# A change to a kernel

A Trainium2 kernel in raw Bass. Each change is traced through the code before it is run; then its result is given, and at the end why.

## The inputs

From the reference program:

~~~python
D_MODEL = 1024
BATCH = 1
SEQ = 512
DEPTH = 1
CHUNK = 64
N_MEM = 256
HEAD_DIM = 64
D_MIX = D_MODEL
FOX_HEADS = D_MIX // 2 // HEAD_DIM
CHK_HEADS = D_MIX // 2 // HEAD_DIM
D_FOX = FOX_HEADS * HEAD_DIM
D_CHK = CHK_HEADS * HEAD_DIM
LEFT_CHUNKS = 8
BAND = (LEFT_CHUNKS + 1) * CHUNK
MAX_REL = 128
N_REL = 2 * MAX_REL + 1
Q_BLOCK = 128
MEM_HEADS = 4
MEM_HEAD_DIM = D_MODEL // MEM_HEADS
D_FF = 4 * D_MODEL
EPS = 1e-6
D_IN = 3 * D_FOX + FOX_HEADS + 3 * D_CHK
DEPTH_2 = 2
N_MIXERS = 2
CONV_WIDTH = 31
HGRN_HEADS = 8
HGRN_DK = D_MODEL // HGRN_HEADS
HGRN_DV = D_MODEL // HGRN_HEADS
FORGET_DIM = HGRN_HEADS * HGRN_DK
D_FF_2 = 4 * D_MODEL
N_CONV_LAYERS = (DEPTH_2 + 1) // 2
N_HGRN_LAYERS = DEPTH_2 // 2
_drawn_inputs = setup_inputs
def setup_inputs(seed=0):
    out = dict(first_inputs(seed))
    for name, value in second_inputs(seed + 1).items():
        if name != "x":
            out[name + "_2"] = value
    return out
def setup_inputs(seed=0):
    import zlib
    import numpy as np
    out = dict(_drawn_inputs(seed))
    spreads = {}
    factors = {'norm1_g_2': 6.932,
     'norm2_g_2': 3.176,
     'ada_b_2': 4.649,
     'conv_dw_b_2': 25.792,
     'conv_ln_g_2': 8.0,
     'conv_ln_b_2': 45.76,
     'hgrn_lb_logits_2': 8.0,
     'hgrn_gn_g_2': 8.0}
    for name, (base, spread) in spreads.items():
        noise = np.random.default_rng([zlib.crc32(name.encode()), seed]).standard_normal(out[name].shape)
        drawn = base * np.exp(spread * noise) if base else spread * noise
        out[name] = __import__('jax').numpy.asarray(drawn.astype(out[name].dtype))
    for name, factor in factors.items():
        out[name] = (out[name] * factor).astype(out[name].dtype)
    return out
~~~

## The kernel

This version passes the check below. Parts that the changes do not touch are left out, as marked.

~~~python
import itertools
from contextlib import ExitStack
import numpy as np
import concourse.bass as bass
from concourse import mybir
F = mybir.dt.float32
FR = mybir.dt.float32r
U32 = mybir.dt.uint32
ALU = mybir.AluOpType
ACT = mybir.ActivationFunctionType
AX = mybir.AxisListType
ADD, MUL, SUB, MAX, MIN = ALU.add, ALU.mult, ALU.subtract, ALU.max, ALU.min
T = 512
KB = 8
EPS = 1e-6
NEG = -1.0e30
NRAW, NSPLIT, NTMP = 2, 3, 5
# ... lines 18 to 25 stand in the diff
for _name, _w in [("mix_pre", 8), ("bf", 1), ("eps", 1), ("mix_out", 8), ("mix_post", 8), ("mem_kv", 8), ("mem_pre", 8), ("mem_post", 8),
                  ("ff_pre", 8), ("ff_post", 8), ("n1", 16), ("n2", 16), ("ada_b", 96), ("dw", 8 * TAPS),
                  ("dw_b", 8), ("ln_g", 8), ("ln_b", 8), ("lbl", 16), ("gn", 8), ("final", 8), ("c", 8)]:
# ... lines 29 to 32 left out
ROOT, SILU, SIGMOID = "natural_log_exp_and_others", "silu_and_others", "sigmoid_and_others"
# ... lines 34 to 36 left out
    def up(self, *key, by=1):
        self.value += by
        self.of[key] = self.value
        return self.sem, by
    def at(self, *key):
        return self.sem, self.of[key] if self.counted else 0
# ... lines 43 to 45 left out
    def wait_ge(self, sem, value):
        if self.e is not None and self.met.get(id(sem), 0) < value:
            self.met[id(sem)] = value
            self.e.wait_ge(sem, value)
# ... lines 50 to 52 left out
    def wait_ge(self, sem, value):
        return self
class Slots:
    def __init__(self, n):
        self.free = [(i, ()) for i in range(n)]
    def get(self):
        return self.free.pop(0)
    def put(self, i, *events):
        self.free.append((i, events))
def run(gen):
    for _ in gen:
        pass
def weave(main, side, ratio, start=0.0):
    acc = start
    for _ in main:
# ... lines 68 to 72 left out
    for _ in side:
# ... lines 74 to 89 left out
def stagger(gens, gap):
    gens, live, more, n = iter(gens), [], True, 0
    while more or live:
        if more and n % gap == 0:
            g = next(gens, None)
            if g is None:
                more = False
# ... lines 97 to 103 left out
def alongside(rounds, work, rates):
    due, left = 0.0, True
    for i, _ in enumerate(rounds):
        due += rates[min(i, len(rates) - 1)]
        while left and due > 0.5:
            size = next(work, None)
            left = size is not None
            due -= size or 0.0
    for _ in work:
        pass
def direct(blk):
# ... lines 115 to 120 stand in the diff
        self.made, self.owed, self.due = 0, [], []
        self.lin, self.obk, self.tmps = Slots(6), Slots(2), Slots(NTMP)
        self.acc, self.nsq, self.tail, self.direct, self.rstd_free = (), 0, None, None, ()
        self.ncol, self.nbusy, self.hidden = 0, 0, None
        self.to_add, self.beside = None, None
        self.build()
# ... lines 127 to 136 stand in the diff
            self.lows()
        return n
# ... lines 139 to 145 stand in the diff
    def paced(self, work):
        for size in work:
# ... lines 148 to 154 left out
    def last_low(self):
# ... lines 156 to 166 stand in the diff
                for j, b in late:
                    self.lin.put(b, *ev(tag, j, b))
                late.clear()
                self.last_low()
        c = 0
# ... lines 172 to 178 stand in the diff
            for m0 in range(0, span, 128 * group):
                parts = []
                for m in range(m0, m0 + 128 * group, 128):
# ... lines 182 to 194 stand in the diff
                if before is not None and len(late) + len(parts) >= hold:
                    before()
                    before = None
                late += [(p["j"], p["b"]) for p in parts]
                if not lag:
                    flush()
                yield width / T
            c += span
        flush()
    def fresh_tm(self, tag, name, k0, c0, src, ev):
        n = self.take(name, k0, c0, 256)
        parts = []
# ... lines 207 to 209 left out
        self.do("lin_tm", n=n, src=src, parts=parts, ks=range(KB))
        self.piece_done[n] = parts[-1]["key"]
        for p in parts:
# ... lines 213 to 261 stand in the diff
            self.do("busy", tag=tag, n=busy, b=b, after=after)
            self.lin.put(b, ("mm", "busy", tag))
            self.acc = (("mm", "busy", tag),)
# ... lines 265 to 267 left out
        s, free = self.tmps.get()
        b, after = self.direct_bank
# ... lines 270 to 282 left out
        w, blk, id_ = 128 * (i + 1), 4 * g + p, (g, p, i)
# ... lines 284 to 288 left out
        wait = []
# ... lines 290 to 304 left out
        wait = []
# ... lines 306 to 308 left out
        for u, free in zip(us, wait):
# ... lines 310 to 352 left out
    def post_pre(self, tag, nxt, src):
# ... lines 354 to 386 left out
        self.rstd_free = (("dve", "post", tag, KB - 1),)
    def x_event(self, tag, j):
# ... lines 389 to 398 stand in the diff
            held = s
        self.do("mod_lo", tag=tag, j=KB - 1, s=held)
        self.tmps.put(held, ("lo", tag, KB - 1))
        self.rstd_free = (("dve", "mod", tag, KB - 1),)
    def ffn(self, tag, w1, r1, w2, r2, src, scaled, ev2):
        def to_hidden(q):
            def ev(t, j, b):
                s, free = self.tmps.get()
                self.do("hidden", tag=tag, lin=t, q=q, j=j, b=b, s=s, after=free, scaled=scaled)
                self.last_low()
                self.hidden = dict(tag=tag, q=q, j=j, s=s)
                if scaled:
                    self.rstd_free = (("dve", "relu", tag, q, j),)
                self.tmps.put(s, ("lo", tag, q, j))
                return (("dve" if scaled else "act", "relu", tag, q, j),)
            return ev
        for q in range(4):
            yield from self.linear((tag, 1, q), w1, r1, 1024 * q, 1024, src, to_hidden(q),
                                   before=(lambda: self.close(tag, 1024)) if scaled and q == 0 else None,
                                   fresh=4 if q == 0 else 0, hold=5)
# ... lines 419 to 430 stand in the diff
        do = self.do
        self.lslots, self.pslots = Slots(6), Slots(4)
        self.ob, self.chead = {}, {}
        self.made = 1
        src = ("h", "mix")
        def first_squares(j):
            for x in (j, j + 1):
                if x < 5:
# ... lines 439 to 445 stand in the diff
                        do("tail", j=x, s=self.tail[0], t=s)
                        self.tmps.put(s, ("dve", "tail", x))
# ... lines 448 to 464 left out
            def ev(t, j, b):
                do("ev_q", lin=t, j=j, b=b, blk=base + j)
                return (("dve", "q", base + j),)
            return ev
        def to_k(base):
            def ev(t, j, b):
                do("ev_k", lin=t, j=j, b=b, blk=base + j)
                self.rstd_free = (("dve", "k", base + j),)
                return (("dve", "k", base + j),)
            return ev
        def to_v(g):
            def ev(t, i, c, b, key):
                do("ev_v", lin=key, g=g, i=i, c=c, b=b)
                return (("act", "v", g, i, c),)
# ... lines 479 to 533 left out
        self.rstd_free = (("dve", "ynorm", KB - 1),)
        def to_block(tag):
            def ev(t, j, b):
                if j == KB - 1:
                    self.square(tag, j, ("bank", b), (("mm", "lin", t, j),), last=True)
                do("ev_block", tag=tag, lin=t, j=j, b=b)
                if j < KB - 1:
                    self.square(tag, j, ("ymix", j), (("act", "y", tag, j),))
                return (("act", "y", tag, j),)
# ... lines 543 to 578 left out
        run(stagger((munit(h, i) for h in range(4) for i in range(4)), 1))
# ... lines 580 to 582 left out
            def ev(t, j, b):
                do("ev_y", q=q, lin=t, j=j, b=b)
                who = "act" if q == 0 else "dve"
                if q == 3:
                    self.square("ff_post", j, ("yff", j), ((who, "y", q, j),), last=j == KB - 1)
                return ((who, "y", q, j),)
# ... lines 589 to 614 left out
        src = ("h", "c1")
# ... lines 616 to 621 left out
            def ev(t, j, b):
                s, free = self.tmps.get()
                do("ev_u", lin=t, b=b, s=s, a=abank[blk], blk=blk, after=free)
                self.tmps.put(s, ("dve", "u", blk))
                return (("act", "sig", blk),)
# ... lines 627 to 670 left out
        for blk in range(KB):
# ... lines 672 to 711 left out
        last = taps_pe(KB - 1)
# ... lines 713 to 717 left out
        db, free = self.lin.get()
# ... lines 719 to 726 left out
        b, after = self.lin.get()
# ... lines 728 to 731 left out
        self.acc = (("mm", "mean"),)
# ... lines 733 to 740 left out
        self.rstd_free = (("dve", "lng", KB - 1),)
# ... lines 742 to 746 left out
        src = ("h", "r1")
# ... lines 748 to 764 left out
                def ev(t, j, b):
                    do("sig_z", lin=t, h=h, d=d, b=b, after=xfree[x])
                    self.after(2, lambda: do("ev_z", h=h, d=d, qs=st["qs"]))
                    if d == 1:
                        def then():
                            (s, free), (keys, kfree) = self.tmps.get(), self.tmps.get()
                            do("keysum", h=h, s=s, after=free)
                            do("gather", h=h, g=1, s=keys, after=kfree)
                            head[h] = (s, st["qs"], keys)
                        self.after(2, then)
                    return (("act", "hf", h, d),)
# ... lines 776 to 781 left out
        ends, gslot, normed = {}, {}, set()
# ... lines 783 to 786 left out
        def sums(h):
            b, free = self.lin.get()
            do("hsum", h=h, b=b, after=free)
            ends[h]["b"] = b
        def end(past):
            h = past["h"]
            do("hnorm", **past)
            self.obk.put(past["o"], ("dve", "ho", h))
            normed.add(h)
            gate_out(h)
        def scan(h):
# ... lines 798 to 805 left out
            for lev in range(8):
# ... lines 807 to 811 left out
                if lev < 5:
                    keys, free = self.tmps.get()
# ... lines 814 to 822 left out
                if past and lev == 1:
                    sums(h - 1)
# ... lines 825 to 831 stand in the diff
                b, free = self.lin.get()
# ... lines 833 to 842 left out
        def to_g(h):
            def ev(t, j, b):
                s, free = self.tmps.get()
                do("sig_g", lin=t, h=h, b=b, s=s, after=free)
                def then():
# ... lines 848 to 856 stand in the diff
            if h + 1 < KB:
                yield from project(h + 1)
            if h in values_at:
                yield from self.linear_tm(("hv", values_at[h]), "hgrn_in", 0, 3072 + 256 * values_at[h], 256, src, to_hv,
                                          keep=True)
            for g in gates_at.get(h, ()):
                yield from self.linear(("hg", g), "hgrn_in", 0, 4096 + 128 * g, 128, src, to_g(g), nc_=128, lag=True,
                                       keep=True)
# ... lines 865 to 868 left out
        for _ in range(12 + lead):
            next(first)
        for h in range(KB - 1):
            size = 12 + (8 if h in values_at else 4 * len(gates_at[h])) - (lead if h == 0 else 0)
            alongside(scan(h), self.paced(beside_scan(h)) if h else first, [size / sum(pace) * p for p in pace])
        last = scan(KB - 1)
        alongside((next(last) for _ in range(7)), self.paced(beside_scan(KB - 1)), [16 / 7.3 * p for p in pace])
        def split(j):
# ... lines 877 to 902 stand in the diff
        def sem(name):
            return ctx.enter_context(nc.semaphore(name))
# ... lines 905 to 919 left out
        s_mm = Flag(sem("s_psum_ready"))
        s_whi, s_wlo, s_wlo_pool = (Flag(sem(f"s_weight_{n}")) for n in ("high", "low", "low_by_pool"))
        s_hi, s_lo = Flag(sem("s_block_high")), Flag(sem("s_block_low"))
        s_act, s_dve, s_pool = Flag(sem("s_act_tile")), Flag(sem("s_dve_tile")), Flag(sem("s_pool_tile"))
        flags = {"mm": s_mm, "act": s_act, "dve": s_dve, "pool": s_pool, "hi": s_hi, "lo": s_lo}
        LANDED = 16
        xT = sb(ctx, "xT", [128, KB, T])
        hH = sb(ctx, "hH", [128, KB, T], FR)
        hL = sb(ctx, "hL", [128, KB, T], FR)
        raw = sb(ctx, "raw", [128, NRAW, 2048])
        wH = sb(ctx, "wH", [128, NSPLIT, 2048], FR)
        wL = sb(ctx, "wL", [128, NSPLIT, 2048], FR)
        tmp = sb(ctx, "tmp", [128, NTMP, T])
        rstd = sb(ctx, "rstd", [128, T])
        nacc = sb(ctx, "nacc", [128, T])
# ... lines 935 to 937 left out
        mod = sb(ctx, "mod", [128, 96])
        modA = sb(ctx, "modA", [128, 32])
        ident, ones = cst[:, 0:128], cst[:, 128:256]
        banks = [ctx.enter_context(nc.psum_tensor(f"bank{i}", [128, T], F)) for i in range(8)]
        def vc(name, j):
            return vec[:, VEC[name] + j:VEC[name] + j + 1]
# ... lines 944 to 952 left out
        with ExitStack() as st:
            st.enter_context(nc.sbuf_tensor("keep", [128, 26, T], F))
# ... lines 955 to 974 left out
            ho = sb(st, "ho", [128, KB, T])
# ... lines 976 to 989 left out
        def block(name, j):
            if name in ("ymix", "bank"):
                return ymix[j] if name == "ymix" else banks[j][:]
            return {"xT": xT, "qk": qk, "yff": yff}[name][:, j, :]
# ... lines 994 to 996 left out
        def low(n):
            return s_wlo_pool if by_pool(n) else s_wlo
# ... lines 999 to 1015 left out
        def modcol(lay, seg, j):
            return mod[:, 48 * lay + 8 * seg + j:48 * lay + 8 * seg + j + 1]
        def modgain(lay, i, j):
            return modA[:, 16 * lay + 8 * i + j:16 * lay + 8 * i + j + 1]
# ... lines 1020 to 1026 left out
        def event(ev):
            if ev[0] == "x":
                return s_x[ev[1]], LANDED
            if ev[0] == "rows":
                return s_rows, LANDED
            return flags[ev[0]].at(*ev[1:])
# ... lines 1033 to 1036 left out
        def levels(h, lev):
# ... lines 1038 to 1042 left out
            low = view(hT, T0, [[512, 2], [2 * g, n]])
# ... lines 1044 to 1047 left out
        def tensor_program(pe):
            mm = pe.e.matmul
            for it in plan.items:
# ... lines 1051 to 1054 left out
                                                          "level8", "hout", "hsum", "square_mm") else ():
                    pe.wait_ge(*event(ev))
# ... lines 1057 to 1066 stand in the diff
                                for ev in p["after"]:
                                    pe.wait_ge(*event(ev))
# ... lines 1069 to 1074 stand in the diff
                            i = mm(out, wL[:, s, m:m + 128], xh[:, k, 0:width], start=False, stop=k == KB - 1)
                            if k == KB - 1:
                                i.then_inc(*s_mm.up(*p["key"]))
# ... lines 1078 to 1108 left out
                elif kind == "close" and it["total"] is not None:
# ... lines 1110 to 1121 stand in the diff
                    m.then_inc(*s_mm.up("busy", it["tag"]))
                elif kind == "square_mm":
                    pe.wait_ge(*s_act.at("sqm", it["tag"], it["j"]))
                    mm(banks[it["b"]][:], ones, tmp[:, it["s"], :], start=it["j"] == 0, stop=it["j"] == KB - 1).then_inc(
# ... lines 1126 to 1275 left out
        def scalar_program(act):
            do = act.e.activation
            held = [None]
            def tables(name):
                if held[0] != name:
                    held[0] = name
                    act.e.preload_act_table_set(name)
# ... lines 1283 to 1287 left out
            for it in plan.items:
# ... lines 1289 to 1304 left out
                elif kind == "split0":
                    j = it["j"]
                    act.wait_ge(s_x[j // 2], LANDED)
# ... lines 1308 to 1317 stand in the diff
                    act.wait_ge(s_vec0, LANDED)
                    do(out, banks[it["b"]][:, 0:4], ACT.Ln, bias=vc("eps", 0), scale=1.0 / 1024).then_inc(
                        *s_act.up("rows", it["tag"]))
# ... lines 1321 to 1327 stand in the diff
                        act.wait_ge(*s_pool.at("bias", (0, 7, 3)))
# ... lines 1329 to 1341 stand in the diff
                    act.wait_ge(*event(plan.x_event(it["tag"], it["j"])))
                    do(tmp[:, it["s"], :], xT[:, it["j"], :], ACT.Square).then_inc(*s_act.up("sqm", it["tag"], it["j"]))
# ... lines 1344 to 1359 left out
                elif kind == "soft_exp":
                    for u in it["us"]:
                        c = u["c"]
                        nm, rs = small[:, c + 1:c + 2], small[:, c + 2:c + 3]
                        L = Lb[:, u["l"], 0:u["w"]]
# ... lines 1365 to 1458 left out
                elif kind == "ada_sum":
# ... lines 1460 to 1465 left out
                    for q in range(4):
                        act.e.dma_start(mod[:, 16 * ch + 4 * q:16 * ch + 4 * q + 4],
                                        view(arow, 0, [[4, 128], [1, 4]], p0=32 * q, parts=1)).then_inc(s_mod, LANDED)
# ... lines 1469 to 1476 stand in the diff
                    tables(SIGMOID)
# ... lines 1478 to 1625 left out
                elif kind == "sig_g":
                    for ev in it["after"]:
                        act.wait_ge(*event(ev))
                    tables(SIGMOID)
                    act.wait_ge(*s_mm.at("lin", it["lin"], 0))
# ... lines 1631 to 1642 stand in the diff
                kind = it["kind"]
                if kind == "weight_lo":
                    n = it["n"]
                    if n >= len(plan.pieces) or by_pool(n):
# ... lines 1647 to 1655 stand in the diff
                    dve.wait_ge(s_first[q // 2], LANDED)
                    dve.wait_ge(*s_whi.at(0, q))
                    e.tensor_tensor(wL[:, 0, c], raw[:, 0, c], wH[:, 0, c].bitcast(F), SUB).then_inc(*s_wlo.up(0, q))
# ... lines 1659 to 1676 left out
                    e.scalar_tensor_tensor(out=qk[:, it["blk"], :], in0=banks[it["b"]][:], scalar=0.125, in1=rstd[:],
                                           op0=MUL, op1=MUL).then_inc(*s_dve.up("q", it["blk"]))
# ... lines 1679 to 1683 left out
                    e.tensor_tensor(qk[:, 8 + it["blk"], :], banks[it["b"]][:], rstd[:], MUL).then_inc(
                        *s_dve.up("k", it["blk"]))
# ... lines 1686 to 1696 left out
                    e.scalar_tensor_tensor(out=g, in0=z, scalar=0.0, in1=g, op0=MAX, op1=ADD).then_inc(*s_dve.up("gate", 5))
                    dve.wait_ge(*s_dve.at("gate", 5))
                    e.tensor_tensor_scan(z, g, g, 0.0, ADD, ALU.bypass).then_inc(*s_dve.up("gate", 6))
# ... lines 1700 to 1741 left out
                    e.tensor_copy(qk[:, it["blk"], :], banks[6 + it["o"]][:]).then_inc(*s_dve.up("y", it["blk"]))
# ... lines 1743 to 1850 left out
                elif kind == "ada_mod":
# ... lines 1852 to 1856 left out
                    for lay, i, nm, seg in ((0, 0, "n1", 1), (0, 1, "n2", 4), (1, 0, "n1", 1), (1, 1, "n2", 4)):
                        m0, o = 48 * lay + 8 * seg, 16 * lay + 8 * i
                        if m0 // 16 == ch:
                            dve.wait_ge(*s_dve.at("mod", ch))
                            e.scalar_tensor_tensor(out=modA[:, o:o + 8], in0=mod[:, m0:m0 + 8], scalar=1.0,
                                                   in1=vec[:, VEC[nm] + 8 * lay:VEC[nm] + 8 * lay + 8],
                                                   op0=ADD, op1=MUL).then_inc(*s_dve.up("modA", lay, i))
                elif kind == "mod":
                    tag, j = it["tag"], it["j"]
# ... lines 1866 to 1875 stand in the diff
                    dve.wait_ge(*s_hi.at(tag, j))
                    e.scalar_tensor_tensor(out=hL[:, j, :], in0=tmp[:, it["s"], :], scalar=modcol(lay, 3 * i, j),
                                           in1=hH[:, j, :].bitcast(F), op0=ADD, op1=SUB).then_inc(*s_lo.up(tag, j))
                elif kind == "resid":
                    j = it["j"]
# ... lines 1881 to 1888 stand in the diff
                    dve.wait_ge(*s_mm.at("lin", ("a", blk), 0))
                    dve.wait_ge(*event(plan.x_event("ff_post", KB - 1)))
                    dve.wait_ge(*event(plan.x_event("ff_post", KB - 2)))
# ... lines 1892 to 1905 left out
                        e.scalar_tensor_tensor(out=yc[:, blk, :] if it["last"] else y, in0=uc[:, blk, k:k + T], scalar=w,
                                               in1=y, op0=MUL, op1=ADD).then_inc(*s_dve.up("tap", blk, k))
# ... lines 1908 to 2005 left out
                    e.tensor_tensor(low, low, up, MUL).then_inc(*s_dve.up("low", h, lev))
# ... lines 2007 to 2024 left out
                elif kind == "gate_out":
                    h = it["h"]
                    dve.wait_ge(*s_dve.at("hg", h))
                    dve.wait_ge(*s_dve.at("ho", h))
                    e.tensor_tensor(ho[:, h, :], ho[:, h, :], tmp[:, it["s"], :], MUL).then_inc(*s_dve.up("hog", h))
                elif kind == "ho_split":
# ... lines 2031 to 2041 stand in the diff
            for it in plan.items:
                kind = it["kind"]
                if kind == "weight_lo":
                    n = it["n"]
                    if n >= len(plan.pieces) or not by_pool(n):
# ... lines 2047 to 2056 stand in the diff
                        pool.wait_ge(*event(ev))
                    e.tensor_tensor(nacc[:], nacc[:], tmp[:, it["s"], :], ADD).then_inc(*s_pool.up("acc", it["tag"], it["j"]))
# ... lines 2059 to 2078 left out
                elif kind == "post_x" and it["pool"]:
# ... lines 2080 to 2083 left out
                        pool.wait_ge(s_x[j // 2], LANDED)
# ... lines 2085 to 2090 stand in the diff
                    e.memset(uc[:, :, 0:15], 0.0).then_inc(*s_pool.up("pad", 0))
                    e.memset(uc[:, :, T + 15:T + 31], 0.0).then_inc(*s_pool.up("pad"))
# ... lines 2093 to 2121 left out
        def sync_program(sp):
# ... lines 2123 to 2138 left out
            for it in plan.items:
# ... lines 2140 to 2181 left out
                elif kind == "masks":
                    sp.wait_ge(*event(plan.x_event("m1x", KB - 1)))
# ... lines 2184 to 2190 stand in the diff
        for program in programs:
# ... lines 2192 to 2196 left out
        def _(eng):
            sync_program(Lane(eng))
        @block_.gpsimd
        def _(eng):
            pool_program(Lane(eng))
        @block_.vector
        def _(eng):
            vector_program(Lane(eng))
        @block_.scalar
        def _(eng):
# ... lines 2207 to 2220 left out
        k0 = conv_first(b)
# ... lines 2222 to 2225 left out
    parts = [_columns(x["g_mix_pre"][0]), bf, np.full((128, 1), EPS, f32), _columns(x["g_fox_out"][0]), _columns(x["g_chk_out"][0]),
             _columns(x["g_mix_post"][0]), _columns(x["g_mem_kv"][0]), _columns(x["g_mem_pre"][0]),
             _columns(x["g_mem_post"][0]), _columns(x["g_ff_pre"][0]), _columns(x["g_ff_post"][0]),
             _columns(x["norm1_g_2"].reshape(-1)), _columns(x["norm2_g_2"].reshape(-1)),
             _columns(x["ada_b_2"].reshape(-1)), dw, _columns(x["conv_dw_b_2"][0]), _columns(x["conv_ln_g_2"][0]),
             _columns(x["conv_ln_b_2"][0]), _columns(x["hgrn_lb_logits_2"].reshape(-1)),
# ... lines 2232 to 2266 left out
~~~

## The check

Each version is built for the chip and then run in the instruction-level simulator with its race detector on. The run must end, and the outputs must be finite and agree with the reference within bounds. A version can fail by a data race, a semaphore race, a deadlock, NaN or inf, wrong values, a read of memory that it has not written, or a refusal by the build. The simulator fills memory that was never written with NaN and refuses most reads of bytes that still belong to an earlier tile.

## Change 1, to the kernel above

~~~diff
--- before.py
+++ after.py
@@ -18,8 +18,9 @@
 TAPS = 31
 QUADS = 4
 BY_POOL = (0, 2, 4, 5)
-BUSY = 4
+BUSY = 3
 EARLY = 6
+OUT_POOL = 2
 RW, RM = 1.4, 0.52
 VEC = {}
 _n = 0
@@ -115,6 +116,8 @@
     return blk in (0, KB - 1)
 def conv_first(blk):
     return 15
+def cols(fine):
+    return ((slice(0, T // 2), (0,)), (slice(T // 2, T), ())) if fine else ((slice(0, T), ()),)
 class Schedule:
     def __init__(self):
         self.items, self.pieces, self.piece_done = [], [], {}
@@ -127,10 +130,10 @@
     def do(self, kind, **kw):
         kw["kind"] = kind
         self.items.append(kw)
-    def take(self, name, k0, c0, nc_, ahead=True):
+    def take(self, name, k0, c0, nc_, ahead=True, keep=False):
         n = len(self.pieces)
         self.pieces.append((name, k0, c0, nc_))
-        self.lows()
+        self.lows(1 if keep else 99)
         if ahead:
             self.highs(n + NSPLIT)
         if n == 0:
@@ -139,7 +142,7 @@
     def highs(self, n):
         while self.made < n:
             self.do("weight_hi", n=self.made)
-            self.owed.append(self.made)
+            self.owed += [(self.made, 0), (self.made, 1)]
             self.made += 1
     def after(self, steps, then):
         self.due.append([steps, then])
@@ -156,11 +159,11 @@
         if self.hidden is not None:
             self.do("hidden_lo", **self.hidden)
             self.hidden = None
-    def lows(self):
-        for n in self.owed:
-            self.do("weight_lo", n=n)
-        self.owed.clear()
-    def linear(self, tag, name, k0, c0, ncols, src, ev, width=T, nc_=256, before=None, lag=False, fresh=0, hold=1, keep=False, ahead=True):
+    def lows(self, most=99):
+        for n, x in self.owed[:most]:
+            self.do("weight_lo", n=n, x=x)
+        del self.owed[:most]
+    def linear(self, tag, name, k0, c0, ncols, src, ev, width=T, nc_=256, before=None, lag=False, fresh=0, hold=1, keep=False, step=2, ahead=True):
         late = []
         def flush():
             if before is None:
@@ -172,7 +175,7 @@
         while c < ncols:
             group = fresh if c == 0 and fresh else 1
             span = max(nc_, 128 * group)
-            ns = [self.take(name, k0, c0 + c + x, nc_, ahead=ahead and x == 0) for x in range(0, span, nc_)]
+            ns = [self.take(name, k0, c0 + c + x, nc_, ahead=ahead and x == 0, keep=keep) for x in range(0, span, nc_)]
             if self.beside is not None:
                 self.beside()
                 self.beside = None
@@ -182,13 +185,13 @@
                     b, after = self.lin.get()
                     parts.append(dict(n=ns[m // nc_], m=m % nc_, b=b, after=after, key=("lin", tag, (c + m) // 128),
                                       j=(c + m) // 128))
-                for k in range(0, KB, 2):
-                    self.do("lin", nc=nc_, src=src, width=width, parts=parts, ks=(k, k + 1))
-                    if k < 6:
+                for k in range(0, KB, step):
+                    self.do("lin", nc=nc_, src=src, width=width, parts=parts, ks=range(k, k + step))
+                    if k + step < KB:
                         yield width / T
                         flush()
-                    if k == 2 and not keep:
-                        self.lows()
+                    if k == 2:
+                        self.lows(1 if keep else 99)
                 for x, n in enumerate(ns):
                     if m0 < nc_ * (x + 1) <= m0 + 128 * group:
                         self.piece_done[n] = parts[-1]["key"]
@@ -213,49 +216,54 @@
             self.lin.put(p["b"], *ev(tag, p["i"], 0, p["b"], p["key"]))
     def linear_tm(self, tag, name, k0, c0, ncols, src, ev, width=T, keep=False):
         for c in range(0, ncols, 256):
-            n = self.take(name, k0, c0 + c, 256)
+            n = self.take(name, k0, c0 + c, 256, keep=keep)
             for i in range(width // 128):
                 b, after = self.lin.get()
                 parts = [dict(i=i, b=b, after=after, key=("lin", tag, c, i))]
                 self.do("lin_tm", n=n, src=src, parts=parts, ks=range(4))
                 yield 1.0
-                if i == 1 and not keep:
-                    self.lows()
+                if i == 1:
+                    self.lows(1 if keep else 99)
                 self.do("lin_tm", n=n, src=src, parts=parts, ks=range(4, KB))
                 if i == width // 128 - 1:
                     self.piece_done[n] = parts[0]["key"]
                 self.lin.put(b, *ev(tag, i, c, b, parts[0]["key"]))
                 yield 1.0
-    def square(self, tag, j, blk, after, last=False, by="pool"):
+    def square(self, tag, j, blk, after, last=False, by="pool", fine=False):
         if last:
             s, free = self.tmps.get()
             self.tail = (s, ("act", "sq", tag, j))
-            self.do("square", tag=tag, j=j, blk=blk, s=s, after=(*after, *free), add=None)
+            self.do("square", tag=tag, j=j, blk=blk, s=s, after=after, free=free, add=None, fine=fine)
             return
         if self.nsq == 0:
-            self.do("square", tag=tag, j=j, blk=blk, s=None, after=(*after, *self.acc), add=None)
+            self.do("square", tag=tag, j=j, blk=blk, s=None, after=after, free=self.acc, add=None, fine=False)
             self.acc = (("act", "sq", tag, j),)
         else:
             s, free = self.tmps.get()
-            self.do("square", tag=tag, j=j, blk=blk, s=s, after=(*after, *free), add=self.acc, by=by)
+            self.do("square", tag=tag, j=j, blk=blk, s=s, after=after, free=free, add=self.acc, by=by, fine=False)
             self.to_add = dict(tag=tag, j=j, s=s, add=self.acc)
             self.tmps.put(s, (by, "acc", tag, j))
             self.acc = ((by, "acc", tag, j),)
         self.nsq += 1
-    def close(self, tag, size, busy=0, out=None):
+    def close(self, tag, size, busy=0, out=None, fine=False):
         if self.direct is not None:
             b, after, total, tail = self.direct[0], (), None, None
             key = self.direct[1]
             self.direct = None
         else:
             b, after = self.lin.get()
+            if fine:
+                b2, more = self.lin.get()
+                after = (*after, *more)
             total, tail, key = self.acc, self.tail, ("mm", "sum", tag)
             self.tail = None
             if tail is not None:
                 self.tmps.put(tail[0], key)
-        self.do("close", tag=tag, size=size, b=b, after=after, total=total, tail=tail, key=key, rstd_free=self.rstd_free,
-                out=out)
+        self.do("close", tag=tag, size=size, bs=(b, b2) if fine else (b,), after=after, total=total, tail=tail, key=key, rstd_free=self.rstd_free,
+                out=out, fine=fine)
         self.lin.put(b, ("act", "ln", tag))
+        if fine:
+            self.lin.put(b2, ("act", "ln", tag))
         self.acc, self.nsq = (key,), 0
         if busy:
             b, after = self.lin.get()
@@ -389,10 +397,11 @@
         pool = tag == "ff_post" and j in BY_POOL
         return ("pool" if pool else "dve", "x", tag, j)
     def mod_norm(self, tag, before):
-        self.close(tag, 1024, busy=BUSY)
+        fine = before != "ff_post"
+        self.close(tag, 1024, busy=BUSY, fine=fine)
         for j in range(KB):
             s, free = self.tmps.get()
-            self.do("mod", tag=tag, j=j, s=s, after=(*free, self.x_event(before, j)))
+            self.do("mod", tag=tag, j=j, s=s, fine=fine and j == 0, after=(*free, self.x_event(before, j)))
             if j:
                 self.do("mod_lo", tag=tag, j=j - 1, s=held)
                 self.tmps.put(held, ("lo", tag, j - 1))
@@ -419,12 +428,12 @@
             yield from self.linear((tag, 2, q), w2, r2 + 1024 * q, 0, 1024, ("hid", tag, q), ev2(q))
     def to_x(self, tag, gate, before, last, part=0):
         def ev(t, j, b):
-            self.do("resid", tag=tag, part=part, lin=t, gate=gate, j=j, b=b,
+            self.do("resid", tag=tag, part=part, lin=t, gate=gate, j=j, b=b, fine=last and j == KB - 1,
                     after=(self.x_event(before, j) if part == 0 else ("dve", "x", (tag, part - 1), j),))
             key = ("dve", "x", tag if last else (tag, part), j)
             self.items[-1]["key"] = key
             if last:
-                self.square(tag, j, ("xT", j), (key,), last=j == KB - 1)
+                self.square(tag, j, ("xT", j), (key,), last=j == KB - 1, fine=j == KB - 1)
             return (key,)
         return ev
     def build(self):
@@ -439,7 +448,7 @@
                     self.square("mix", x, ("xT", x), (("x", x // 2),))
                 else:
                     s, free = self.tmps.get()
-                    do("square", tag="mix", j=x, blk=("xT", x), s=s, after=(("x", x // 2), *free), add=None)
+                    do("square", tag="mix", j=x, blk=("xT", x), s=s, after=(("x", x // 2),), free=free, add=None, fine=False)
                     if x == 5:
                         self.tail = (s, ("dve", "tail", 7))
                     else:
@@ -825,7 +834,7 @@
                 if past and lev == 4:
                     do("hroot", **past)
                     self.lin.put(past["b"], ("act", "hln", h - 1))
-                if past and lev == 6:
+                if past and lev == 6 and h < KB - 1:
                     end(past)
                 yield
             for up in range(2):
@@ -848,9 +857,13 @@
                     do("ev_g", h=h, b=b, s=s)
                     gslot[h] = s
                     gate_out(h)
-                self.after(2, then)
+                if h == KB - 1:
+                    final.append(then)
+                else:
+                    self.after(2, then)
                 return (("dve", "hg", h),)
             return ev
+        final = []
         values_at = {0: 1, 2: 2, 4: 3}
         gates_at = {1: (0,), 3: (1,), 5: (2,), 6: (3,), 7: (4, 5, 6, 7)}
         def beside_scan(h):
@@ -877,26 +890,45 @@
             do("ho_split", j=j, after=(("mm", *self.piece_done[last_h]),))
         last_h = len(self.pieces) - 1
         self.lows()
-        for j in range(KB - 1):
+        out = self.linear("hgrn_out", "hgrn_out", 0, 0, 1024, ("h", "ho"), self.to_x("r1x", (1, 2), "m1x", True), fresh=4,
+                          step=1)
+        for j in range(3):
             split(j)
-        out = self.linear("hgrn_out", "hgrn_out", 0, 0, 1024, ("h", "ho"), self.to_x("r1x", (1, 2), "m1x", True), fresh=4)
-        for _ in range(2):
-            next(last)
-            next(out)
+        next(last)
+        for j in range(3, KB - 2):
+            split(j)
+        final[0]()
+        end(ends[KB - 2])
+        split(KB - 2)
+        next(out)
+        next(out)
+        next(last)
+        next(out)
+        next(out)
+        next(last)
+        next(out)
         run(last)
+        sums(KB - 1)
         next(out)
-        sums(KB - 1)
         do("hroot", **ends[KB - 1])
         self.lin.put(ends[KB - 1]["b"], ("act", "hln", KB - 1))
         end(ends[KB - 1])
         split(KB - 1)
         run(out)
         self.mod_norm("m2", "r1x")
-        run(self.ffn("mlp2", "mlp1", 1024, "mlp2", 4096, ("h", "m2"), False,
-                     lambda q: self.to_x("m2x", (1, 5), "r1x", q == 3, q)))
-        self.close("final", 1024)
-        for j in range(KB):
-            do("out", j=j)
+        def to_last(q):
+            add = self.to_x("m2x", (1, 5), "r1x", q == 3, q)
+            def ev(t, j, b):
+                keys = add(t, j, b)
+                if q == 3 and 2 < j < 3 + OUT_POOL:
+                    do("out_gain", j=j - 3)
+                return keys
+            return ev
+        run(self.ffn("mlp2", "mlp1", 1024, "mlp2", 4096, ("h", "m2"), False, to_last))
+        b, free = self.lin.get()
+        self.close("final", 1024, out=(b, free), fine=True)
+        for j in (2, 3, 0, 4, 5, 1, 6, 7):
+            do("out", j=j, rb=b)
 def build_program(nc, a):
     plan = Schedule()
     with ExitStack() as ctx:
@@ -1057,10 +1089,6 @@
                 if kind == "lin":
                     nc_, width, src = it["nc"], it["width"], it["src"]
                     xh, xl = operand(src)
-                    for p in it["parts"]:
-                        x = it["ks"][0] // 2 if p["n"] == 0 else 1
-                        pe.wait_ge(*s_whi.at(p["n"], x))
-                        pe.wait_ge(*low(p["n"]).at(p["n"], x))
                     for k in it["ks"]:
                         if k == 0:
                             for p in it["parts"]:
@@ -1069,6 +1097,9 @@
                         pe.wait_ge(*s_hi.at(*src[1:], k))
                         pe.wait_ge(*s_lo.at(*src[1:], k))
                         for p in it["parts"]:
+                            x = k // 2 if p["n"] == 0 else 1
+                            pe.wait_ge(*s_whi.at(p["n"], x))
+                            pe.wait_ge(*low(p["n"]).at(p["n"], x))
                             out, s, m = banks[p["b"]][:, 0:width], p["n"] % NSPLIT, nc_ * k + p["m"]
                             mm(out, wH[:, s, m:m + 128], xh[:, k, 0:width], start=k == 0, stop=False)
                             mm(out, wH[:, s, m:m + 128], xl[:, k, 0:width], start=False, stop=False)
@@ -1110,12 +1141,14 @@
                     pe.wait_ge(s_cst, LANDED)
                     for ev in it["total"]:
                         pe.wait_ge(*event(ev))
-                    out, tail = banks[it["b"]][:], it["tail"]
-                    m = mm(out, ones, nacc[:], start=True, stop=tail is None)
-                    if tail is not None:
-                        pe.wait_ge(*event(tail[1]))
-                        m = mm(out, ones, tmp[:, tail[0], :], start=False, stop=True)
-                    m.then_inc(*s_mm.up("sum", it["tag"]))
+                    tail = it["tail"]
+                    for (c, end), b in zip(cols(it["fine"]), it["bs"]):
+                        out = banks[b]
+                        m = mm(out[:, c], ones, nacc[:, c], start=True, stop=tail is None)
+                        if tail is not None:
+                            pe.wait_ge(*event((*tail[1], *end)))
+                            m = mm(out[:, c], ones, tmp[:, tail[0], c], start=False, stop=True)
+                        m.then_inc(*s_mm.up("sum", it["tag"], *end))
                 elif kind == "busy":
                     for i in range(it["n"]):
                         m = mm(banks[it["b"]][:], ones, xT[:, 0, :] if it.get("x") else nacc[:], start=True, stop=True)
@@ -1308,10 +1341,14 @@
                     act.wait_ge(s_vec0, LANDED)
                     do(hH[:, j, :], xT[:, j, :], ACT.Copy, scale=vc("mix_pre", j)).then_inc(*s_hi.up("mix", j))
                 elif kind == "square":
-                    for ev in it["after"]:
+                    for ev in it["free"]:
                         act.wait_ge(*event(ev))
                     out = nacc[:] if it["s"] is None else tmp[:, it["s"], :]
-                    do(out, block(*it["blk"]), ACT.Square).then_inc(*s_act.up("sq", it["tag"], it["j"]))
+                    for c, end in cols(it["fine"]):
+                        for ev in it["after"]:
+                            act.wait_ge(*event((*ev, *end)))
+                        do(out[:, c], block(*it["blk"])[:, c], ACT.Square).then_inc(
+                            *s_act.up("sq", it["tag"], it["j"], *end))
                 elif kind == "close_rows":
                     out = small[:, 224:228]
                     act.wait_ge(*s_mm.at("rows", it["tag"]))
@@ -1321,7 +1358,6 @@
                     act.wait_ge(*s_act.at("rows", it["tag"]))
                     do(out, out, ACT.Exp, scale=-0.5).then_inc(*s_act.up("row_rstd", it["tag"]))
                 elif kind == "close":
-                    act.wait_ge(*event(it["key"] if it["key"][0] == "mm" else ("mm", *it["key"])))
                     r = rstd[:]
                     if it["tag"] == "fox":
                         r = yr[:]
@@ -1329,13 +1365,22 @@
                     else:
                         for ev in it["rstd_free"]:
                             act.wait_ge(*event(ev))
-                    do(r, banks[it["b"]][:], ACT.Ln, bias=vc("eps", 0), scale=1.0 / it["size"]).then_inc(
-                        *s_act.up("ln", it["tag"]))
-                    act.wait_ge(*s_act.at("ln", it["tag"]))
+                    root = banks[it["out"][0]][:] if it["out"] else r
                     for ev in it["out"][1] if it["out"] else ():
                         act.wait_ge(*event(ev))
-                    do(banks[it["out"][0]][:] if it["out"] else r, r, ACT.Exp, scale=-0.5).then_inc(
-                        *s_act.up("rstd", it["tag"]))
+                    for (c, end), b in zip(cols(it["fine"]), it["bs"]):
+                        act.wait_ge(*event((*it["key"], *end)))
+                        do(r[:, c], banks[b][:, c], ACT.Ln, bias=vc("eps", 0), scale=1.0 / it["size"]).then_inc(
+                            *s_act.up("ln", it["tag"], *end))
+                        act.wait_ge(*s_act.at("ln", it["tag"], *end))
+                        do(root[:, c], r[:, c], ACT.Exp, scale=-0.5).then_inc(*s_act.up("rstd", it["tag"], *end))
+                    if it["tag"] == "final":
+                        act.wait_ge(*s_act.at("rstd", "final"))
+                        do(r, r, ACT.Exp, scale=-0.5).then_inc(*s_act.up("rstd_sb", "final"))
+                elif kind == "out_gain":
+                    j = it["j"]
+                    act.wait_ge(*s_act.at("sq", "m2x", j))
+                    do(xT[:, j, :], xT[:, j, :], ACT.Copy, scale=vc("final", j)).then_inc(*s_act.up("out_gain", j))
                 elif kind == "square_mm":
                     for ev in it["free"]:
                         act.wait_ge(*event(ev))
@@ -1469,8 +1514,10 @@
                 elif kind == "mod":
                     tag, j = it["tag"], it["j"]
                     lay, i = MODS[tag]
-                    act.wait_ge(*s_dve.at("mod", tag, j))
-                    do(hH[:, j, :], tmp[:, it["s"], :], ACT.Identity, bias=modcol(lay, 3 * i, j)).then_inc(*s_hi.up(tag, j))
+                    for c, end in cols(it["fine"]):
+                        act.wait_ge(*s_dve.at("mod", tag, j, *end))
+                        do(hH[:, j, c], tmp[:, it["s"], c], ACT.Identity, bias=modcol(lay, 3 * i, j)).then_inc(
+                            *s_hi.up(tag, j, *end))
                 elif kind == "ev_u":
                     for ev in it["after"]:
                         act.wait_ge(*event(ev))
@@ -1631,12 +1678,12 @@
                     do(tmp[:, it["s"], :], banks[it["b"]][:], ACT.Sigmoid).then_inc(*s_act.up("sg", it["h"]))
                 elif kind == "ho_split":
                     j = it["j"]
-                    if j == 0:
-                        tables(ROOT)
                     for ev in it["after"]:
                         act.wait_ge(*event(ev))
                     act.wait_ge(*s_dve.at("hog", j))
                     do(hH[:, j, :], ho[:, j, :], ACT.Copy).then_inc(*s_hi.up("ho", j))
+                    if j == KB - 2:
+                        tables(ROOT)
         def vector_program(dve):
             e = dve.e
             for it in plan.items:
@@ -1647,9 +1694,10 @@
                         continue
                     r, s, w = piece(n)
                     dve.wait_ge(*landed(n))
-                    for x, c in enumerate((slice(0, w // 2), slice(w // 2, w))):
-                        dve.wait_ge(*s_whi.at(n, x))
-                        e.tensor_tensor(wL[:, s, c], raw[:, r, c], wH[:, s, c].bitcast(F), SUB).then_inc(*s_wlo.up(n, x))
+                    x = it["x"]
+                    c = slice(w // 2 * x, w // 2 * x + w // 2)
+                    dve.wait_ge(*s_whi.at(n, x))
+                    e.tensor_tensor(wL[:, s, c], raw[:, r, c], wH[:, s, c].bitcast(F), SUB).then_inc(*s_wlo.up(n, x))
                 elif kind == "first_lo":
                     q = it["q"]
                     c = slice(512 * q, 512 * q + 512)
@@ -1866,10 +1914,11 @@
                     lay, i = MODS[tag]
                     for ev in it["after"]:
                         dve.wait_ge(*event(ev))
-                    dve.wait_ge(*s_act.at("rstd", tag))
                     dve.wait_ge(*s_dve.at("modA", lay, i))
-                    e.scalar_tensor_tensor(out=tmp[:, it["s"], :], in0=xT[:, j, :], scalar=modgain(lay, i, j), in1=rstd[:],
-                                           op0=MUL, op1=MUL).then_inc(*s_dve.up("mod", tag, j))
+                    for c, end in cols(it["fine"]):
+                        dve.wait_ge(*s_act.at("rstd", tag, *end))
+                        e.scalar_tensor_tensor(out=tmp[:, it["s"], c], in0=xT[:, j, c], scalar=modgain(lay, i, j),
+                                               in1=rstd[:, c], op0=MUL, op1=MUL).then_inc(*s_dve.up("mod", tag, j, *end))
                 elif kind == "mod_lo":
                     tag, j = it["tag"], it["j"]
                     lay, i = MODS[tag]
@@ -1881,8 +1930,10 @@
                     dve.wait_ge(*s_mm.at("lin", it["lin"], j))
                     for ev in it["after"]:
                         dve.wait_ge(*event(ev))
-                    e.scalar_tensor_tensor(out=xT[:, j, :], in0=banks[it["b"]][:], scalar=modcol(*it["gate"], j),
-                                           in1=xT[:, j, :], op0=MUL, op1=ADD).then_inc(*s_dve.up(*it["key"][1:]))
+                    for c, end in cols(it["fine"]):
+                        e.scalar_tensor_tensor(out=xT[:, j, c], in0=banks[it["b"]][:, c], scalar=modcol(*it["gate"], j),
+                                               in1=xT[:, j, c], op0=MUL, op1=ADD).then_inc(
+                            *s_dve.up(*it["key"][1:], *end))
                 elif kind == "ev_u":
                     blk = it["blk"]
                     dve.wait_ge(*s_act.at("sig", blk))
@@ -2031,11 +2082,11 @@
                     j = it["j"]
                     dve.wait_ge(*s_hi.at("ho", j))
                     e.tensor_tensor(hL[:, j, :], ho[:, j, :], hH[:, j, :].bitcast(F), SUB).then_inc(*s_lo.up("ho", j))
-                elif kind == "out":
+                elif kind == "out" and it["j"] >= OUT_POOL:
                     j = it["j"]
                     dve.wait_ge(*s_act.at("rstd", "final"))
                     dve.wait_ge(*event(plan.x_event("m2x", j)))
-                    e.scalar_tensor_tensor(out=xT[:, j, :], in0=xT[:, j, :], scalar=vc("final", j), in1=rstd[:],
+                    e.scalar_tensor_tensor(out=xT[:, j, :], in0=xT[:, j, :], scalar=vc("final", j), in1=banks[it["rb"]][:],
                                            op0=MUL, op1=MUL).then_inc(*s_dve.up("out", j))
         def pool_program(pool):
             e = pool.e
@@ -2047,10 +2098,11 @@
                         continue
                     r, s, w = piece(n)
                     pool.wait_ge(*landed(n))
-                    for x, c in enumerate((slice(0, w // 2), slice(w // 2, w))):
-                        pool.wait_ge(*s_whi.at(n, x))
-                        e.tensor_tensor(wL[:, s, c], raw[:, r, c], wH[:, s, c].bitcast(F), SUB).then_inc(
-                            *s_wlo_pool.up(n, x))
+                    x = it["x"]
+                    c = slice(w // 2 * x, w // 2 * x + w // 2)
+                    pool.wait_ge(*s_whi.at(n, x))
+                    e.tensor_tensor(wL[:, s, c], raw[:, r, c], wH[:, s, c].bitcast(F), SUB).then_inc(
+                        *s_wlo_pool.up(n, x))
                 elif kind == "square" and it["add"] is not None and it["by"] == "pool":
                     pool.wait_ge(*s_act.at("sq", it["tag"], it["j"]))
                     for ev in it["add"]:
@@ -2085,6 +2137,11 @@
                     else:
                         pool.wait_ge(*event(plan.x_event("mem_post" if tag == "ff_post" else "mix_post", j)))
                     e.tensor_tensor(xT[:, j, :], xT[:, j, :], y, ADD).then_inc(*s_pool.up("x", tag, j))
+                elif kind == "out" and it["j"] < OUT_POOL:
+                    j = it["j"]
+                    pool.wait_ge(*s_act.at("rstd_sb", "final"))
+                    pool.wait_ge(*s_act.at("out_gain", j))
+                    e.tensor_tensor(xT[:, j, :], xT[:, j, :], rstd[:], MUL).then_inc(*s_pool.up("out", j))
                 elif kind == "pads":
                     pool.wait_ge(*event(plan.x_event("ff_post", KB - 1)))
                     pool.wait_ge(*event(plan.x_event("ff_post", KB - 2)))
@@ -2184,7 +2241,7 @@
                     dma(msk[:], a["masks"]).then_inc(s_msk, LANDED)
                 elif kind == "out":
                     j = it["j"]
-                    sp.wait_ge(*s_dve.at("out", j))
+                    sp.wait_ge(*(s_pool if j < OUT_POOL else s_dve).at("out", j))
                     dma(a["out"][:, j, :], xT[:, j, :]).then_inc(s_out, LANDED)
             sp.wait_ge(s_out, LANDED * KB)
         programs = (tensor_program, scalar_program, vector_program, pool_program, sync_program)
~~~

### Trace

1. Inventory of the hunks, in order.
 - `BUSY` goes 4→3; `OUT_POOL` and `cols` are new.
 - `take`, `highs` and `lows` owe half pieces `(n, x)`, writing `wL`.
 - `linear` gains `step`; `linear_tm` passes `keep`.
 - `square` separates `free` from `after`; `close` takes two banks when fine.
 - `mod_norm`, `to_x` and `first_squares` carry `fine`.
 - In the scan tail, `end(6)` and gate 7's `then` are deferred, and splits and `hgrn_out` steps are reordered.
 - The final stage adds `out_gain`, a root in bank `rb`, and a new output order.
 - Tensor: weight waits move into the k loop; close writes halves.
 - Scalar: square, close, `out_gain` and `mod` change; the `ROOT` load moves.
 - Vector: half `weight_lo`, `mod`, `resid`; `out` reads PSUM.
 - Pool: half `weight_lo`, and `out` for j 0 and 1. Sync picks the matching flag.

2. Half lows. Can a piece be used before its low half is issued, or the queue fall behind? Take piece m with nothing owed. `lows(1)` does nothing, `highs(m+3)` makes m+2 and owes two halves, and k==2 issues (m+2,0). At take m+1, `lows(1)` issues (m+2,1) before m+3 is made. After the first, each kept 128-column piece taken with `ahead` therefore adds two halves and issues two; `linear_tm` does the same through `i == 1`. A kept 256-column piece issues up to three. Raw slot m+2 needs the lows of m, which lie earlier in the list. `self.lows()` empties the queue before `hgrn_out`, whose takes are not kept. This closes.

3. Tensor waits. For n=0, k=0,1 give x=0 and k=6,7 give x=3, matching the quarters of `first_lo`. Other pieces wait for x=1. The x=0 increment is earlier on the same queue and flag, so the count for x=1 covers both. Moving the waits loses none of them.

4. `step=1`. Items have ks 0..7, with a yield after each of 0..6 and another after 7. Six `next(out)` calls emit k=0..5. Five come before `run(last)`, one after. Splits 0..5 and split(6) precede the first of them. k=6 and k=7 come in `run(out)`, after `split(KB - 1)`. No operand is needed before its issue, and the four banks held equal those held before.

5. Deferred gate 7. Its bank is put back with `("dve","hg",7)` before `ev_g` is emitted. Can the tensor queue wait on that bank before `final[0]()`? The bank goes to the end of a six-slot FIFO. Only one `next(last)`, level 7, lies between, and `keys` are taken only for `lev < 5`. Any intervening get takes an older slot. The two up-steps follow `final[0]()`. Gate 6 now holds its tmp slot until `end(ends[6])`, right after `final[0]()`, and gate 7 holds its own until `end(ends[7])`. With at most one scan slot the visible count is at most three of five; the remaining gets are in lines left out. The output-bank pool still holds only heads 6 and 7.

6. Gate order. `final[0]()` sets `gslot[7]`, `end(ends[6])` norms head 6 and calls `gate_out(6)`, and split(6) follows. `end(ends[7])` precedes split(7). Blocks 3, 4 and 5 have been gated by then. `tables(ROOT)` follows split(6), before `hroot` for head 7; the Copy activations before it need no particular set, since the Trainium skill states under "Table sets" that copy is in every one.

7. Fine squares. `resid` for j=7 increments `(x,tag,7,0)` and then `(x,tag,7)`. `square` waits on `(*ev, *end)`, giving exactly these keys, and raises `(sq,tag,7,0)` and the full key. The tail tuple `("act","sq",tag,7)` extends to the same names in the tensor close. All fine closes follow `to_x` with `last`: only the norm fed by `ff_post` is coarse, and `before != "ff_post"` selects that.

8. Fine close and PSUM. Could TensorE write columns 256:512 while ScalarE reads 0:256 of one bank? `zip(cols(...), it["bs"])` assigns different banks b and b2, which the Trainium skill's PSUM page requires of concurrent engines on the same 32-partition quadrant. Each half begins with `start=True` in its own bank, so neither clears the other's bits. Both banks are released on the full `ln` key, after the second read. The combined `after` covers both previous owners.

9. Close key. The old scalar wait prefixed `"mm"` where it was absent; the new one uses `it["key"]` bare. Does a direct close hold an unprefixed key? Its assignment is left out. However, `self.acc = (key,)` stores that key in the form meant for `event`, which looks up `flags[ev[0]]`, and the non-direct key is `("mm","sum",tag)`. The printed lines favour a prefixed key, though `busy` can replace `acc`.

10. `mod` j=0. DVE reads rstd 0:256 after `(rstd,tag,0)`, while ScalarE writes only 256:512. ScalarE's `hH` writes follow the DVE halves, which follow the sum matmul. Older readers of `hH` are earlier matmuls, and TensorE matmuls complete in program order, and VectorE's own low-part reads, which it issues before its `mod` halves. `mod_lo` waits for the full high key. Disjoint columns and full keys protect the rest.

11. Final root. `rb` comes from `lin.get()`, and close waits on its `free` events through `it["out"][1]` before writing. Close takes two other slots; all linear banks have been returned by then. Ln writes rstd, the first Exp fills `rb`, and the in-place Exp waits on full `rstd` and raises `rstd_sb`. DVE waits on full `rstd` and then has one PSUM input. ScalarE no longer touches `rb`, so reading it is orderly.

12. `out_gain`. It is emitted for 0 and 1 at j=3 and 4, after their squares. It waits on `sq`, which waited on the final `resid`; no later `resid` touches these blocks. Pool waits on both `out_gain` and `rstd_sb`, multiplies SBUF operands only, and sync waits on pool's `out`. Product: x × final × rstd, as the DVE blocks give. Each of eight DMAs is still counted in `s_out`.

13. Square fields. `free` is waited before `after`, so both old sets survive. `first_squares` passes both new fields.

14. Weighing. No printed line yields a race or deadlock. The riskiest new accesses are DVE and ScalarE working on split halves of rstd, and TensorE and ScalarE on those of the sums, closed by the two banks and the `*end` keys. Residual risk lies in the unprinted direct key and the tmp occupancy in the scan tail. The forecast is a pass.

Verdict before the run: it passes the check (chance of passing: 82 in 100).

### Result

The version passed the check.

## Why change 1 passed

A near version failed with a data race:

~~~text
PsumBankConflict: PSUM bank conflict (core 0): Activation READ(bank4) and the earlier PE WRITE(bank4) both use PSUM bank 4, partitions 0-31, and nothing orders them: the earlier instruction is PE instruction #4552 and engine Activation is only synchronized with PE instructions through #4550.
Prior Instruction I-13067 :  PE Matmult wait:S[s_act_tile]>=346 out=[dt.float32@bank4_set+256:[[512, 128], [1, 256]]] in=[dt.float32@tmp_set+768:[[2560, 128], [1, 256]], dt.float32@cst_set+128:[[256, 128], [1, 128]]] start_tensor_calc=False stop_tensor_calc=True tile_size=(128, 128) tile_position=(0, 0)  update:S[s_psum_ready]++1
[cut]
~~~

From that version to this one (the hunks that bear on the fault; one other is left out):

~~~diff
--- before.py
+++ after.py
@@ -253,11 +253,16 @@
         else:
             b, after = self.lin.get()
+            if fine:
+                b2, more = self.lin.get()
+                after = (*after, *more)
             total, tail, key = self.acc, self.tail, ("mm", "sum", tag)
             self.tail = None
             if tail is not None:
                 self.tmps.put(tail[0], key)
-        self.do("close", tag=tag, size=size, b=b, after=after, total=total, tail=tail, key=key, rstd_free=self.rstd_free,
+        self.do("close", tag=tag, size=size, bs=(b, b2) if fine else (b,), after=after, total=total, tail=tail, key=key, rstd_free=self.rstd_free,
                 out=out, fine=fine)
         self.lin.put(b, ("act", "ln", tag))
+        if fine:
+            self.lin.put(b2, ("act", "ln", tag))
         self.acc, self.nsq = (key,), 0
         if busy:
@@ -1137,6 +1142,7 @@
                     for ev in it["total"]:
                         pe.wait_ge(*event(ev))
-                    out, tail = banks[it["b"]][:], it["tail"]
-                    for c, end in cols(it["fine"]):
+                    tail = it["tail"]
+                    for (c, end), b in zip(cols(it["fine"]), it["bs"]):
+                        out = banks[b]
                         m = mm(out[:, c], ones, nacc[:, c], start=True, stop=tail is None)
                         if tail is not None:
@@ -1363,11 +1369,12 @@
                     for ev in it["out"][1] if it["out"] else ():
                         act.wait_ge(*event(ev))
-                    for c, end in cols(it["fine"]):
+                    for (c, end), b in zip(cols(it["fine"]), it["bs"]):
                         act.wait_ge(*event((*it["key"], *end)))
-                        do(r[:, c], banks[it["b"]][:, c], ACT.Ln, bias=vc("eps", 0), scale=1.0 / it["size"]).then_inc(
+                        do(r[:, c], banks[b][:, c], ACT.Ln, bias=vc("eps", 0), scale=1.0 / it["size"]).then_inc(
                             *s_act.up("ln", it["tag"], *end))
                         act.wait_ge(*s_act.at("ln", it["tag"], *end))
                         do(root[:, c], r[:, c], ACT.Exp, scale=-0.5).then_inc(*s_act.up("rstd", it["tag"], *end))
                     if it["tag"] == "final":
+                        act.wait_ge(*s_act.at("rstd", "final"))
                         do(r, r, ACT.Exp, scale=-0.5).then_inc(*s_act.up("rstd_sb", "final"))
                 elif kind == "out_gain":
~~~

The easiest place to break is the fine `close`. ScalarE starts its `Ln` on columns 0:256 once `("mm", "sum", tag, 0)` is met, while TensorE goes on to columns 256:512. Disjoint columns do not separate these accesses. The Trainium skill's PSUM page makes two engines collide on the same bank and 32-partition quadrant, whatever the columns.

The near version took one bank for both halves. Its message shows a PE write at `bank4_set+256`, 256 columns wide, with start False and stop True. That is the tail matmul of the second half, PE #4552, while Activation is synchronized only through #4550. The message prints no Activation instruction; it is likely the first-half `Ln`, because the wait ends at #4550, two matmuls before #4552.

Here `b2, more = self.lin.get()` adds a bank, `bs=(b, b2)` carries both, and the two `zip(cols(it["fine"]), it["bs"])` loops give each half its own. `after = (*after, *more)` waits for both earlier owners, and both slots return only on the full `ln` key. The added wait on `("rstd", "final")` orders the in-place Exp after both half Exps; a version lacking only that wait was not run.

The deciding rule stands in the message and the skill page, which agree.

On a chip. No chip run of this version is shown, and a pass in the simulator leaves that open.

The trace in hindsight. The forecast was right. Step 8 decided it: it asked whether TensorE could write 256:512 while ScalarE reads 0:256 of one bank, exactly the near version's fault, and closed it with the two banks. Recounted: six `next(out)` calls emit k=0..5, and `2 < j < 3 + OUT_POOL` gives blocks 0 and 1. Step 5 rested on left-out tmp gets and step 9 on the left-out direct key, with the printed lines only favouring a prefixed one. The pass settles both for the simulator. Step 11's wait on the full `rstd` is among the lines the near version lacked, but its message does not reach that point.

To carry over. When a reduction in PSUM is split into column halves so that ScalarE can read one while TensorE writes the other, check that each half has its own bank and that both banks' earlier owners are awaited.
